# A change to a kernel

A Trainium2 kernel in raw Bass for eight cores. Each change is traced through the code before it is run; then its result is given, and at the end why.

## The inputs

From the reference program:

~~~python
D_MODEL = 1024
BATCH = 8
SEQ = 4096
DEPTH = 2
RET_HEADS = 4
RET_HEAD_DIM = D_MODEL // RET_HEADS
RET_WIDTH = RET_HEADS * RET_HEAD_DIM
RET_CHUNK = 128
ROPE_BASE = 10000.0
CONV_CH = D_MODEL
CONV_K = 3
SWA_HEAD_DIM = 64
SWA_Q_HEADS = D_MODEL // SWA_HEAD_DIM
SWA_KV_HEADS = SWA_Q_HEADS // 8
SWA_WIDTH = SWA_Q_HEADS * SWA_HEAD_DIM
SWA_WINDOW = 128
SWA_BLOCK = 128
N_BRANCH = 3
D_FF = 2816
MACARON_WEIGHT = 0.5
N_MOD = 9
EPS = 1e-6
RET_COLS = 4 * RET_WIDTH
CONV_COLS = 3 * CONV_CH
SWA_COLS = (SWA_Q_HEADS + 2 * SWA_KV_HEADS) * SWA_HEAD_DIM
GATE_COLS = N_BRANCH * D_MODEL
OFF_CONV = RET_COLS
OFF_SWA = OFF_CONV + CONV_COLS
OFF_GATE = OFF_SWA + SWA_COLS
IN_COLS = OFF_GATE + GATE_COLS
kernel_name = 'hybrid_retention_shortconv_swa_macaron'
def setup_inputs(seed: int = 0) -> dict:
    key = jax.random.key(seed)
    ks = jax.random.split(key, 24)
    f32 = jnp.float32
    def nrm(k, shape, scale):
        return jax.random.normal(k, shape, f32) * scale
    def gain(k, shape):
        return 1.0 + 0.05 * jax.random.normal(k, shape, f32)
    Dm = D_MODEL
    return {
        'x': nrm(ks[0], (BATCH, SEQ, Dm), 1.0),
        'c': nrm(ks[1], (BATCH, Dm), 1.0),
        'ada_w': nrm(ks[2], (DEPTH, Dm, N_MOD * Dm), 0.5 * Dm ** -0.5),
        'ada_b': nrm(ks[3], (DEPTH, N_MOD * Dm), 0.02),
        'ffn1_norm': gain(ks[4], (DEPTH, Dm)),
        'ffn1_w1': nrm(ks[5], (DEPTH, Dm, D_FF), Dm ** -0.5),
        'ffn1_w3': nrm(ks[6], (DEPTH, Dm, D_FF), Dm ** -0.5),
        'ffn1_w2': nrm(ks[7], (DEPTH, D_FF, Dm), D_FF ** -0.5),
        'mix_norm': gain(ks[8], (DEPTH, Dm)),
        'w_in': nrm(ks[9], (DEPTH, Dm, IN_COLS), Dm ** -0.5),
        'conv_w': nrm(ks[10], (DEPTH, CONV_K, CONV_CH), CONV_K ** -0.5),
        'swa_sinks': nrm(ks[11], (DEPTH, SWA_Q_HEADS), 1.0),
        'p_ret': nrm(ks[12], (DEPTH, RET_WIDTH, Dm), RET_WIDTH ** -0.5),
        'p_conv': nrm(ks[13], (DEPTH, CONV_CH, Dm), CONV_CH ** -0.5),
        'p_swa': nrm(ks[14], (DEPTH, SWA_WIDTH, Dm), SWA_WIDTH ** -0.5),
        'w_out': nrm(ks[15], (DEPTH, Dm, Dm), Dm ** -0.5),
        'ffn2_norm': gain(ks[16], (DEPTH, Dm)),
        'ffn2_w1': nrm(ks[17], (DEPTH, Dm, D_FF), Dm ** -0.5),
        'ffn2_w3': nrm(ks[18], (DEPTH, Dm, D_FF), Dm ** -0.5),
        'ffn2_w2': nrm(ks[19], (DEPTH, D_FF, Dm), D_FF ** -0.5),
        'final_norm': gain(ks[20], (Dm,)),
    }
~~~

## The kernel

This version passes the check below. Parts that the changes do not touch are left out, as marked.

~~~python
import contextlib
import numpy as np
import concourse.bass as bass
import concourse.mybir as mybir
from concourse.bass_utils import run_bass_kernel_spmd
F32 = mybir.dt.float32
BF16 = mybir.dt.bfloat16
I32 = mybir.dt.int32
AF = mybir.ActivationFunctionType
ALU = mybir.AluOpType
AX = mybir.AxisListType
D = 1024
SEQ = 4096
NCORE = 8
DEPTH = 2
TT = 512
DFF = 2816
NBLK = DFF // 128
RET_H = 4
EPS = 1e-6
IN_COLS = 11520
OFF_CONV = 4096
OFF_SWA = OFF_CONV + 3072
OFF_GATE = OFF_SWA + 1280
NW = 6
NTF = 11
NTB = 8
NCF = 521
NCB = 512
U_ADA = 36
U_F13 = 22
U_F2 = 16
U_IN = 45
U_P = 16
class Sched:
    ENGS = ("pe", "act", "dve", "pool", "sp")
    HOP = 0.15
    def __init__(self, nc):
        self.nc = nc
        self.ops = {e: [] for e in self.ENGS}
        self.last_w = {}
        self.readers = {}
        self.chan_n = {}
        self.chan_last = {}
        self.clk = dict.fromkeys(self.ENGS, 0.0)
        self.dma_clk = 0.0
        self.fin = {}
        self.made = {}
        self.busy = {}
        self.pe_us = 0.0
    def _collect(self, reads, writes):
        deps = {}
        for r in reads:
            t = self.last_w.get(r)
            assert t is not None, r
            deps[t] = True
        for w in writes:
            t = self.last_w.get(w)
            if t is not None and t not in deps:
# ... lines 60 to 63 left out
        return deps
    def _commit(self, token, key, reads, writes, end):
        self.fin[token] = end
        for r in reads:
            self.readers.setdefault(r, {})[key] = token
            self.busy[r] = max(self.busy.get(r, 0.0), end)
        for w in writes:
            self.last_w[w] = token
            self.readers[w] = {}
            self.made[w] = end
            self.busy[w] = end
    def op(self, eng, fn, reads=(), writes=(), us=0.0):
        deps = self._collect(reads, writes)
        idx = len(self.ops[eng])
        token = ("c", eng, idx)
        self.ops[eng].append(dict(fn=fn, deps=deps, kind="c"))
        start = max([self.clk[eng]] + [self.fin[t] + (self.HOP if t[0] == "d" or t[1] != eng else 0.0) for t in deps])
        self.clk[eng] = start + us
        if eng == "pe":
            self.pe_us += us
        self._commit(token, eng, reads, writes, start + us)
        return token
    def dma(self, q, fn, reads=(), writes=(), chan=None, nbytes=0):
        deps = self._collect(reads, writes)
        prev = self.chan_last.get(chan)
        if prev is not None:
            deps.setdefault(prev, True)
        k = self.chan_n.get(chan, 0) + 1
        self.chan_n[chan] = k
        token = ("d", chan, k)
        self.chan_last[chan] = token
        self.ops[q].append(dict(fn=fn, deps=deps, kind="d", chan=chan))
        start = max([self.clk[q]] + [self.fin[t] + self.HOP for t in deps])
        self.clk[q] = start + (0.6 if q == "pool" else 0.1)
        self.dma_clk = max(self.dma_clk, start + 1.0) + nbytes / 300e3
        self._commit(token, ("d", chan), reads, writes, self.dma_clk + 1.0)
        return token
    def emit(self, final_tokens=()):
        nc = self.nc
        need = {e: set() for e in self.ENGS}
        for e in self.ENGS:
            for o in self.ops[e]:
                for t, raw in o["deps"].items():
                    if t[0] == "c":
                        if t[1] == e and e == "pe":
                            continue
                        need[t[1]].add(t[2])
        for t in final_tokens:
            if t[0] == "c":
                need[t[1]].add(t[2])
# ... lines 114 to 121 left out
        sem_e = {e: es.enter_context(nc.semaphore("s_" + e)) for e in ("pe", "act", "dve", "pool")}
        sem_c = {ch: es.enter_context(nc.semaphore("d_%d" % i)) for i, ch in enumerate(self.chan_n)}
        handles = {"pe": nc.tensor, "act": nc.scalar, "dve": nc.vector, "pool": nc.gpsimd, "sp": nc.sync}
        self.nwaits = 0
        def run_stream(e, extra_final=False):
            h = handles[e]
            known = {}
            for i, o in enumerate(self.ops[e]):
# ... lines 130 to 144 left out
                if o["kind"] == "d":
                    ins.then_inc(sem_c[o["chan"]], 16)
                elif (e, i) in vals:
                    ins.then_inc(sem_e[e], 1)
# ... lines 149 to 156 left out
            def _(x):
                run_stream("sp", extra_final=True)
            @block.tensor
            def _(x):
                run_stream("pe")
            @block.scalar
            def _(x):
                run_stream("act")
            @block.vector
            def _(x):
                run_stream("dve")
            @block.gpsimd
            def _(x):
                run_stream("pool")
        es.close()
def _pack_stationary(W, col_chunks, rowperm=None):
    if rowperm is not None:
        W = W[rowperm]
    out = np.empty((len(col_chunks), 128, 8, 128), np.float32)
    Wr = W.reshape(8, 128, W.shape[1])
    for c, cols in enumerate(col_chunks):
        if isinstance(cols, slice):
            blk = Wr[:, :, cols]
        else:
            blk = Wr[:, :, cols]
        out[c] = blk.transpose(1, 0, 2)
    return out
def _pair_units(chunks):
    n2 = chunks.shape[0]
    assert n2 % 2 == 0
    u = chunks.reshape(n2 // 2, 2, 128, 8, 128).transpose(0, 2, 1, 3, 4)
    return u.reshape(n2 // 2 * 128, 2048)
def _sl(a, n=128):
    return slice(a, a + n)
def _swa_q_cols(c):
    return np.concatenate([OFF_SWA + c * 64 + np.arange(64), OFF_SWA + (c + 8) * 64 + np.arange(64)])
_SWA_ROWPERM = np.array([(kc + 8 * (p // 64)) * 64 + p % 64 for kc in range(8) for p in range(128)])
def _layer_units_in(w_in):
    units = []
    for hd in range(RET_H):
        base = hd * 256
# ... lines 198 to 205 left out
    for c2 in range(4):
        ch = _pack_stationary(w_in, [_sl(OFF_CONV + (2 * c2) * 128), _sl(OFF_CONV + (2 * c2 + 1) * 128)])
        units.append(_pair_units(ch))
    for c2 in range(4):
# ... lines 210 to 214 left out
        for c2 in range(4):
# ... lines 216 to 219 left out
    return u
def _sq_units(W, rowperm=None):
    ch = _pack_stationary(W, [_sl(c * 128) for c in range(8)], rowperm)
    return _pair_units(ch)
def _ffn13_units(w1, w3):
    a = w1.reshape(8, 128, NBLK, 128).transpose(2, 1, 0, 3)
    b = w3.reshape(8, 128, NBLK, 128).transpose(2, 1, 0, 3)
    u = np.stack([a, b], axis=2)
    return np.ascontiguousarray(u).reshape(NBLK * 128, 2048)
def _ffn2_units(w2):
    a = w2.reshape(NBLK, 128, 8, 128).transpose(2, 1, 0, 3)
    a = a.reshape(8, 128, 2, 11, 128).transpose(0, 2, 1, 3, 4)
    return np.ascontiguousarray(a).reshape(16 * 128, 1408)
def _ada_units(ada_w):
    ch = ada_w.reshape(8, 128, 72, 128).transpose(2, 1, 0, 3)
    return _pair_units(np.ascontiguousarray(ch))
def _fm(v):
    return np.ascontiguousarray(v.reshape(-1, 128).T)
def _const_tables(seq):
    h = np.arange(RET_H, dtype=np.float64)
    gam = 1.0 - np.exp2(-5.0 - h)
    i = np.arange(128, dtype=np.float64)
    rel = i[None, :] - i[:, None]
    intra = np.where(rel[None] >= 0, gam[:, None, None] ** -(i[None, :, None] + 1.0), 0.0)
    xi = gam[None, :] ** (i[:, None] + 1.0)
    zeta = gam[None, :] ** (127.0 - i[:, None])
    cd = [float(np.float32(g ** 128)) for g in gam]
    cF = np.zeros((128, NCF), np.float32)
    cF[:, 0:512] = intra.transpose(1, 0, 2).reshape(128, 512)
    cF[:, 512] = EPS
    cF[:, 513:517] = zeta
    cF[:, 517:521] = 4.0 * EPS / (xi * xi)
    cB = np.zeros((128, NCB), np.float32)
    cB[:, 0:128] = np.eye(128)
    cB[:, 128:256] = 1.0
    j = np.arange(128)[:, None]
    ii = np.arange(128)[None, :]
    cB[:, 256:384] = j > ii
    cB[:, 384:512] = j <= ii
    inv = np.power(np.float32(10000.0), -np.linspace(0.0, 1.0, 128, dtype=np.float32)).astype(np.float32)
    ang = (np.arange(seq, dtype=np.float32)[:, None] * inv[None, :]).astype(np.float32)
    rope = np.stack([np.cos(ang.astype(np.float64)).T, np.sin(ang.astype(np.float64)).T], axis=1).astype(np.float32)
    return cF, cB, np.ascontiguousarray(rope), cd
class Bufs:
    def __init__(self, S, kind, tiles):
        self.S, self.kind, self.tiles = S, kind, tiles
        self.idle = list(range(len(tiles)))
    def get(self):
        i = min(self.idle, key=lambda j: self.S.busy.get((self.kind, j), 0.0))
        self.idle.remove(i)
        return self.tiles[i], (self.kind, i)
    def put(self, *keys):
        for k in keys:
            assert k[0] == self.kind and k[1] not in self.idle
            self.idle.append(k[1])
def together(S, *streams):
    live = [[g, 0.0] for g in streams]
    while live:
        now = S.clk["pe"]
        e = min(live, key=lambda x: max(x[1], now))
        try:
            e[1] = next(e[0])
        except StopIteration:
            live.remove(e)
        if live:
            yield min(x[1] for x in live)
def in_turn(*streams):
    for g in streams:
        yield from g
def side_by_side(S, *streams):
    live = [[g, 0.0, 0.0, total] for g, total in streams]
    while live:
        now = S.clk["pe"]
        ready = [x for x in live if x[1] <= now]
        e = min(ready, key=lambda x: x[2] / x[3]) if ready else min(live, key=lambda x: x[1])
        before = S.pe_us
        try:
            e[1] = next(e[0])
        except StopIteration:
            live.remove(e)
        e[2] += S.pe_us - before
def build_program(seq=SEQ, depth=DEPTH):
    ntiles = seq // TT
    L = depth
    cd = _const_tables(128)[3]
    nc = bass.Bass("TRN2", target_bir_lowering=False, dynamic_dma_scratch_size=4096)
    xT = nc.dram_tensor("xT", [128, 8, seq], F32, kind="ExternalInput").ap()
    cTd = nc.dram_tensor("cT", [128, 8], F32, kind="ExternalInput").ap()
    vecsd = nc.dram_tensor("vecs", [128, L * 128 + 8], F32, kind="ExternalInput").ap()
    cFd = nc.dram_tensor("cF", [128, NCF], F32, kind="ExternalInput").ap()
    cBd = nc.dram_tensor("cB", [128, NCB], F32, kind="ExternalInput").ap()
    roped = nc.dram_tensor("rope", [128, 2, seq], F32, kind="ExternalInput").ap()
    w_ada = nc.dram_tensor("w_ada", [L * U_ADA * 128, 2048], F32, kind="ExternalInput").ap()
    w_f13 = nc.dram_tensor("w_f13", [L * 2 * U_F13 * 128, 2048], F32, kind="ExternalInput").ap()
    w_f2 = nc.dram_tensor("w_f2", [L * 2 * U_F2 * 128, 1408], F32, kind="ExternalInput").ap()
    w_in = nc.dram_tensor("w_in", [L * U_IN * 128, 2048], F32, kind="ExternalInput").ap()
    w_p = nc.dram_tensor("w_p", [L * U_P * 128, 2048], F32, kind="ExternalInput").ap()
    b_f13 = nc.dram_tensor("b_f13", [L * 2 * U_F13 * 128, 2048], BF16, kind="Internal").ap()
    b_f2 = nc.dram_tensor("b_f2", [L * 2 * U_F2 * 128, 1408], BF16, kind="Internal").ap()
    b_in = nc.dram_tensor("b_in", [L * U_IN * 128, 2048], BF16, kind="Internal").ap()
    b_p = nc.dram_tensor("b_p", [L * U_P * 128, 2048], BF16, kind="Internal").ap()
    W13, W2, WIN, WP = ("f13", w_f13, b_f13), ("f2", w_f2, b_f2), ("in", w_in, b_in), ("p", w_p, b_p)
    oT = nc.dram_tensor("oT", [128, 8, seq], F32, kind="ExternalOutput").ap()
    S = Sched(nc)
    A = nc.alloc_sbuf_tensor
    hT = [A("hT%d" % i, [128, 8, TT], F32) for i in range(2)]
    uT = [A("uT%d" % i, [128, 8, TT], BF16) for i in range(2)]
    act = A("act", [128, NBLK, TT], BF16)
    ya = A("ya", [128, 8, TT], BF16)
    yb = A("yb", [128, 8, TT], BF16)
    yc = A("yc", [128, 8, TT], BF16)
    qk = A("qk", [128, 8, TT], BF16)
    gS = [A("gS%d" % i, [128, 2, TT], BF16) for i in range(2)]
    vtok = [A("vtok%d" % i, [128, 4, 256], BF16) for i in range(2)]
    ktok = [A("ktok%d" % i, [128, 4, 256], BF16) for i in range(2)]
# ... lines 335 to 338 left out
    ropeS = A("ropeS", [128, 2, TT], F32)
# ... lines 340 to 363 left out
    PS = Bufs(S, "ps", [nc.alloc_psum_tensor("ps%d" % i, [128, 512], F32) for i in range(8)])
    TF = Bufs(S, "tf", [A("tF%d" % i, [128, TT], F32) for i in range(NTF)])
    TB = Bufs(S, "tb", [A("tB%d" % i, [128, TT], BF16) for i in range(NTB)])
    WB = Bufs(S, "wb", [A("wb%d" % i, [128, 2048], BF16) for i in range(NW)])
    def rdy(*keys):
        return max(S.made.get(k, 0.0) for k in keys)
    def mm(out, lhsT, rhs, start, stop, reads, writes, n=512):
        S.op("pe", lambda: nc.tensor.matmul(out, lhsT=lhsT, rhs=rhs, start=start, stop=stop), reads, writes, max(n, 64) / 2400 + 0.003)
    def tpose(out, in_, reads, writes):
        S.op("pe", lambda: nc.tensor.transpose(out=out, in_=in_, identity=ident), reads, writes, 0.065)
    def actv(out, in_, func, reads, writes, n=512, **kw):
        S.op("act", lambda: nc.scalar.activation(out=out, in_=in_, func=func, **kw), reads, writes, 0.2 + n / 1200)
    def tt(out, a, b, op, reads, writes, n=512, eng="dve"):
        h = nc.vector if eng == "dve" else nc.gpsimd
        S.op(eng, lambda: h.tensor_tensor(out=out, in0=a, in1=b, op=op), reads, writes, 0.16 + n / 960 if eng == "dve" else 0.3 + n / 500)
    def stt(out, a, s, b, op0, op1, reads, writes, n=512):
        S.op("dve", lambda: nc.vector.scalar_tensor_tensor(out=out, in0=a, scalar=s, in1=b, op0=op0, op1=op1), reads, writes, 0.2 + n / 960)
    def ts(out, a, s1, s2, op0, op1, reads, writes, n=8):
        kw = {} if s2 is None else dict(op1=op1)
        S.op("dve", lambda: nc.vector.tensor_scalar(out=out, in0=a, scalar1=s1, scalar2=s2, op0=op0, **kw), reads, writes, 0.1 + n / 960)
    def pcopy(out, in_, reads, writes, n=8):
        S.op("pool", lambda: nc.gpsimd.tensor_copy(out, in_), reads, writes, 0.2 + n / 900)
    unwritten = []
    cached = set()
    def write_back(leave):
        while len(unwritten) > leave:
            src, sk, dst, dk, nb = unwritten.pop(0)
            S.dma("sp", lambda src=src, dst=dst: nc.sync.dma_start(out=dst, in_=src), [sk], [dk], ("back", sk[1]), nb)
    def wload(W, unit, ncols=2048, keep=True):
        name, wide, half = W
        t, k = WB.get()
        while any(u[1] == k for u in unwritten):
            write_back(len(unwritten) - 1)
        r0 = unit * 128
        dk = ("dram", name, unit)
        if dk in cached:
            src = half[r0:r0 + 128, 0:ncols]
            S.dma("sp", lambda: nc.sync.dma_start(out=t[:, 0:ncols], in_=src), [dk], [k], ("wb", k[1]), 256 * ncols)
        else:
            src = wide[r0:r0 + 128, 0:ncols]
            S.dma("pool", lambda: nc.gpsimd.dma_start(out=t[:, 0:ncols], in_=src), [], [k], ("cast", k[1]), 512 * ncols)
            if keep:
                cached.add(dk)
                unwritten.append((t[:, 0:ncols], k, half[r0:r0 + 128, 0:ncols], dk, 256 * ncols))
        write_back(2)
        return t, k
    def proj(w, wk, o, rhs, rkeys, p, pk):
        for kc in range(8):
            mm(p[:], w[:, (o * 8 + kc) * 128:(o * 8 + kc + 1) * 128], rhs(kc), kc == 0, kc == 7, [wk, rkeys[kc]], [pk])
    S.dma("sp", lambda: nc.sync.dma_start(out=cF[:], in_=cFd), [], ["cF"], "c0", 4)
    S.dma("sp", lambda: nc.sync.dma_start(out=vecs[:], in_=vecsd), [], ["vecs"], "c1", 4)
    S.dma("sp", lambda: nc.sync.dma_start(out=cT[:], in_=cTd), [], ["cT"], "c2", 4)
    S.dma("pool", lambda: nc.gpsimd.dma_start(out=cB[:], in_=cBd), [], ["cB"], "c3", 4)
    actv(ctan[:], cT[:], AF.Tanh, ["cT"], ["ctan"], 8, scale=0.5)
    stt(ctan[:], ctan[:], 1.0, cT[:], ALU.add, ALU.mult, ["ctan", "cT"], ["ctan"], 8)
    ts(cact[:], ctan[:], 0.5, None, ALU.mult, ALU.bypass, ["ctan"], ["cact"])
    S.op("dve", lambda: nc.vector.memset(S32[:], 0.0), [], [("S32", i) for i in range(L * RET_H)], 4.5)
    S.op("dve", lambda: nc.vector.memset(convst[:], 0.0), [], [("cst", i) for i in range(L * 8)], 0.1)
    for l in range(L):
        S.op("dve", lambda l=l: nc.vector.memset(skT[l][:], 0.0), [], [("skT", l)], 0.8)
        S.op("dve", lambda l=l: nc.vector.memset(svt[l][:], 0.0), [], [("svt", l)], 0.8)
        actv(es[:, l, :], vecs[:, l * 128 + 120:l * 128 + 128], AF.Exp, ["vecs"], [("es", l)], 8)
    def ada(l, vectors):
        vb = l * 128
        for m in vectors:
            p, pk = PS.get()
            for u in range(4 * m, 4 * m + 4):
                w, wk = wload(("ada", w_ada, None), l * U_ADA + u, keep=False)
                for o in range(2):
                    for kc in range(8):
                        oc = 2 * u + o - 8 * m
                        mm(p[:, oc:oc + 1], w[:, (o * 8 + kc) * 128:(o * 8 + kc + 1) * 128], cact[:, kc:kc + 1], kc == 0, kc == 7, [wk, "cact"], [pk], 64)
                WB.put(wk)
                if u < 4 * m + 3:
                    yield 0.0
            tt(modv[:, l, 8 * m:8 * m + 8], p[:, 0:8], vecs[:, vb + 8 * m:vb + 8 * m + 8], ALU.add, [pk, "vecs"], [("mod", l, m)], 8)
            PS.put(pk)
            if m in (1, 4, 7):
                dst, nv = {1: (0, 72), 4: (2, 80), 7: (3, 88)}[m]
                stt(der[:, l, dst, :], modv[:, l, 8 * m:8 * m + 8], 1.0, vecs[:, vb + nv:vb + nv + 8], ALU.add, ALU.mult, [("mod", l, m), "vecs"], [("der", l, dst)], 8)
            elif m in (2, 5, 8):
                dst, f = {2: (1, 0.25), 5: (5, 0.5), 8: (4, 0.25)}[m]
                ts(der[:, l, dst, :], modv[:, l, 8 * m:8 * m + 8], f, None, ALU.mult, ALU.bypass, [("mod", l, m)], [("der", l, dst)])
            yield 0.0
    class Squares:
        def __init__(self, par):
            self.par, self.acc = par, None
        def add(self, kc):
            h, hk = hT[self.par][:, kc, :], ("h", self.par, kc)
            if kc == 0:
                self.acc = TF.get()
                actv(self.acc[0][:], h, AF.Square, [hk], [self.acc[1]])
            elif kc < 7:
                q, qk_ = TF.get()
                actv(q[:], h, AF.Square, [hk], [qk_])
                a, ak = self.acc
                if kc == 6:
                    self.accb = TB.get()
                    tt(self.accb[0][:], a[:], q[:], ALU.add, [ak, qk_], [self.accb[1]], eng="pool")
                    TF.put(ak)
                else:
                    tt(a[:], a[:], q[:], ALU.add, [ak, qk_], [ak], eng="pool")
                TF.put(qk_)
            else:
                self.last = TB.get()
                actv(self.last[0][:], h, AF.Square, [hk], [self.last[1]])
        def rstd(self):
            p, pk = PS.get()
            mm(p[:], ones_b128, self.accb[0][:], True, False, ["cB", self.accb[1]], [pk])
            mm(p[:], ones_b128, self.last[0][:], False, True, ["cB", self.last[1]], [pk])
            TB.put(self.accb[1], self.last[1])
            r, rk = TF.get()
            actv(r[:], p[:], AF.Ln, [pk, "cF"], [rk], scale=1.0 / D, bias=eps_ap)
            PS.put(pk)
            actv(r[:], r[:], AF.Exp, [rk], [rk], scale=-0.5)
            return r, rk
    def norm_to_u(sq, l, a_idx, sh_idx):
        par = sq.par
        yield rdy(sq.accb[1], sq.last[1])
        r, rk = sq.rstd()
        for kc in range(8):
            n, nk = TF.get()
            stt(n[:], hT[par][:, kc, :], der[:, l, a_idx, kc:kc + 1], r[:], ALU.mult, ALU.mult, [("h", par, kc), rk, ("der", l, a_idx)], [nk])
            actv(uT[par][:, kc, :], n[:], AF.Identity, [nk, ("mod", l, sh_idx)], [("u", par, kc)], bias=modv[:, l, 8 * sh_idx + kc:8 * sh_idx + kc + 1], scale=1.0)
            TF.put(nk)
        TF.put(rk)
    def u_of(par):
        return (lambda kc: uT[par][:, kc, :]), [("u", par, kc) for kc in range(8)]
    def ffn(par, l, which, gs_idx):
        rhs, uk = u_of(par)
        for blk in range(NBLK):
            yield rdy(uk[7]) - 1.5 if blk == 0 else 0.0
            w, wk = wload(W13, (l * 2 + which) * U_F13 + blk)
            pA, ak = PS.get()
            pB, bk = PS.get()
            proj(w, wk, 0, rhs, uk, pA, ak)
            proj(w, wk, 1, rhs, uk, pB, bk)
            WB.put(wk)
            t, tk = TF.get()
            actv(t[:], pA[:], AF.Tanh, [ak], [tk], scale=0.5)
            stt(t[:], t[:], 1.0, pA[:], ALU.add, ALU.mult, [tk, ak], [tk])
            tt(act[:, blk, :], pB[:], t[:], ALU.mult, [bk, tk], [("act", blk)])
            PS.put(ak, bk)
            TF.put(tk)
        sq = Squares(par)
        for oc in range(8):
            for half in range(2):
                yield rdy(("act", 21)) - 1.0 if oc == 0 and half == 1 else 0.0
                if half == 0:
                    pC, ck = PS.get()
                w, wk = wload(W2, (l * 2 + which) * U_F2 + oc * 2 + half, 1408)
                for j in range(11):
                    blk = half * 11 + j
                    mm(pC[:], w[:, j * 128:(j + 1) * 128], act[:, blk, :], blk == 0, blk == NBLK - 1, [wk, ("act", blk)], [ck])
                WB.put(wk)
            stt(hT[par][:, oc, :], pC[:], der[:, l, gs_idx, oc:oc + 1], hT[par][:, oc, :], ALU.mult, ALU.add, [ck, ("der", l, gs_idx), ("h", par, oc)], [("h", par, oc)])
            PS.put(ck)
            sq.add(oc)
        return sq
    def rope(pq, dst, dk, scale):
        t = [TF.get() for _ in range(4)]
        for (x, xk), src, tab in zip(t, (0, 1, 1, 0), (0, 1, 0, 1)):
            p, pk = pq[src]
            if scale is None:
                tt(x[:], p[:], ropeS[:, tab, :], ALU.mult, [pk, "rope"], [xk])
            else:
                stt(x[:], p[:], scale, ropeS[:, tab, :], ALU.mult, ALU.mult, [pk, "rope"], [xk])
        tt(dst[:, 0, :], t[0][0][:], t[1][0][:], ALU.subtract, [t[0][1], t[1][1]], [dk[0]])
        tt(dst[:, 1, :], t[2][0][:], t[3][0][:], ALU.add, [t[2][1], t[3][1]], [dk[1]])
        TF.put(*(x[1] for x in t))
    def ret_views(hd):
        s = hd % 2
        q, qkk = qk[:, 2 * s:2 * s + 2, :], [("qk", 2 * s), ("qk", 2 * s + 1)]
        k, kk = qk[:, 4 + 2 * s:6 + 2 * s, :], [("qk", 4 + 2 * s), ("qk", 5 + 2 * s)]
        return s, q, qkk, k, kk
    def ret_proj(par, l, hd):
        rhs, uk = u_of(par)
        s, q, qkk, k, kk = ret_views(hd)
        base = l * U_IN + hd * 4
        for part, (dst, dk, sc) in enumerate(((q, qkk, None), (k, kk, 1.0 / 16.0))):
            yield rdy(uk[7]) - 1.5
            w, wk = wload(WIN, base + part)
            pq = [PS.get(), PS.get()]
            for dc in range(2):
                proj(w, wk, dc, rhs, uk, *pq[dc])
            WB.put(wk)
            rope(pq, dst, dk, sc)
            PS.put(pq[0][1], pq[1][1])
        yield 0.0
        w, wk = wload(WIN, base + 3)
        for c2 in range(2):
            p, pk = PS.get()
            for cc in range(2):
                ch = 2 * c2 + cc
                for kc in range(8):
                    mm(p[:, cc * 256:(cc + 1) * 256], uT[par][:, kc, ch * 128:(ch + 1) * 128], w[:, kc * 256:(kc + 1) * 256], kc == 0, kc == 7, [wk, uk[kc]], [pk], 256)
            actv(vtok[s][:, 2 * c2:2 * c2 + 2, :], p[:], AF.Copy, [pk], [("vtok", s)])
            PS.put(pk)
        WB.put(wk)
        yield rdy(*kk)
        p, pk = PS.get()
        pb = p[:].bitcast(BF16)
        for ch in range(4):
            for dc in range(2):
                tpose(pb[:, ch * 256 + dc * 128:ch * 256 + (dc + 1) * 128], k[:, dc, ch * 128:(ch + 1) * 128], [kk[dc], "cB"], [pk])
        actv(ktok[s][:], pb, AF.Copy, [pk, "cF"], [("ktok", s)], 1024, scale=zeta(hd))
        PS.put(pk)
        yield 0.0
        w, wk = wload(WIN, base + 2)
        for dc in range(2):
            p, pk = PS.get()
            proj(w, wk, dc, rhs, uk, p, pk)
            t, tk = TF.get()
            actv(t[:], p[:], AF.Tanh, [pk], [tk], scale=0.5)
            stt(gS[s][:, dc, :], t[:], 1.0, p[:], ALU.add, ALU.mult, [tk, pk], [("gS", s)])
            PS.put(pk)
            TF.put(tk)
# ... lines 581 to 605 left out
        for c2 in range(2):
# ... lines 607 to 637 left out
    def retention(par, l):
        yield from ret_proj(par, l, 0)
        for hd in range(RET_H):
            if hd + 1 < RET_H:
                yield from together(S, ret_recur(l, hd), ret_proj(par, l, hd + 1))
            else:
                yield from ret_recur(l, hd)
    def conv(par, l):
        rhs, uk = u_of(par)
        vb = l * 128 + 96
        for c in range(8):
            yield rdy(uk[7]) - 1.5
            w, wk = wload(WIN, l * U_IN + 16 + c)
            pc, pck = PS.get()
            px, pxk = PS.get()
            proj(w, wk, 0, rhs, uk, pc, pck)
            proj(w, wk, 1, rhs, uk, px, pxk)
            WB.put(wk)
            a, ak = TF.get()
            actv(a[:], pc[:], AF.Copy, [pck], [ak])
            PS.put(pck)
            z, zk, ck = zb[c % 2], ("zb", c % 2), ("cst", l * 8 + c)
            pcopy(z[:, 0:2], convst[:, l * 8 + c, :], [ck], [zk])
            tt(z[:, 2:TT + 2], px[:], a[:], ALU.mult, [pxk, ak], [zk])
            PS.put(pxk)
            pcopy(convst[:, l * 8 + c, :], z[:, TT:TT + 2], [zk], [ck])
            actv(a[:], z[:, 0:TT], AF.Copy, [zk, "vecs"], [ak], scale=vecs[:, vb + c:vb + c + 1])
            for j in (1, 2):
                stt(a[:], z[:, j:TT + j], vecs[:, vb + 8 * j + c:vb + 8 * j + 1 + c], a[:], ALU.mult, ALU.add, [zk, "vecs", ak], [ak])
            yield 0.0
            if c % 2 == 0:
                wb_, wbk = wload(WIN, l * U_IN + 24 + c // 2)
            p, pk = PS.get()
            proj(wb_, wbk, c % 2, rhs, uk, p, pk)
            if c % 2 == 1:
                WB.put(wbk)
            tt(yb[:, c, :], p[:], a[:], ALU.mult, [pk, ak], [("yb", c)])
            PS.put(pk)
            TF.put(ak)
    def swa(par, l, t):
        rhs, uk = u_of(par)
        base = l * U_IN + 28
        for c2 in range(4):
            yield rdy(uk[7]) - 1.5
            w, wk = wload(WIN, base + c2)
            for o in range(2):
                p, pk = PS.get()
                proj(w, wk, o, rhs, uk, p, pk)
                actv(yc[:, 2 * c2 + o, :], p[:], AF.Copy, [pk], [("yc", 2 * c2 + o, n) for n in range(4)], scale=0.125)
                PS.put(pk)
            WB.put(wk)
        yield 0.0
        w, wk = wload(WIN, base + 4)
        p, pk = PS.get()
        proj(w, wk, 0, rhs, uk, p, pk)
        actv(skT[l][:, 128:128 + TT], p[:], AF.Copy, [pk], [("skT", l)])
        PS.put(pk)
        p, pk = PS.get()
        for ch in range(4):
            for kc in range(8):
                mm(p[:, ch * 128:(ch + 1) * 128], uT[par][:, kc, ch * 128:(ch + 1) * 128], w[:, (8 + kc) * 128:(9 + kc) * 128], kc == 0, kc == 7, [wk, uk[kc]], [pk], 160)
        WB.put(wk)
        actv(svt[l][:, 1:5, :], p[:], AF.Copy, [pk], [("svt", l)])
        PS.put(pk)
        for n in range(4):
# ... lines 703 to 705 left out
            for hg in range(2):
# ... lines 707 to 709 left out
                P = {}
# ... lines 711 to 738 left out
            for hg in range(2):
                o, ok = pO[hg]
                tt(yc[:, 4 * hg:4 * hg + 4, tok], o[:].rearrange("p (a b) -> p a b", a=4), den[:, hg, :].rearrange("p (a b) -> p a b", a=4), ALU.mult, [ok, ("den", hg)], [("yc", 4 * hg + i, n) for i in range(4)])
                PS.put(ok)
        pcopy(skT[l][:, 0:128], skT[l][:, TT:TT + 128], [("skT", l)], [("skT", l)], 128)
        pcopy(svt[l][:, 0, :], svt[l][:, 4, :], [("svt", l)], [("svt", l)], 128)
    def merge(par, l):
        rhs, uk = u_of(par)
        ys = ((ya, [[("ya", c)] for c in range(8)]), (yb, [[("yb", c)] for c in range(8)]), (yc, [[("yc", c, n) for n in range(4)] for c in range(8)]))
        for oc2 in range(4):
            m = [None, None]
            for b in range(3):
                wg, wgk = wload(WIN, l * U_IN + 33 + b * 4 + oc2)
                wp, wpk = wload(WP, l * U_P + b * 4 + oc2)
                y, yk = ys[b]
                for o in range(2):
                    oc = 2 * oc2 + o
                    yield rdy(*(k for c in yk for k in c)) - 1.7 if oc2 == 0 else 0.0
                    pg, pgk = PS.get()
                    pp, ppk = PS.get()
                    proj(wg, wgk, o, rhs, uk, pg, pgk)
                    for kc in range(8):
                        mm(pp[:], wp[:, (o * 8 + kc) * 128:(o * 8 + kc + 1) * 128], y[:, kc, :], kc == 0, kc == 7, [wpk] + yk[kc], [ppk])
                    x, xk = TF.get()
                    actv(x[:], pg[:], AF.Tanh, [pgk], [xk], scale=0.5)
                    PS.put(pgk)
                    stt(x[:], x[:], 1.0, pp[:], ALU.add, ALU.mult, [xk, ppk], [xk])
                    PS.put(ppk)
                    if b == 0:
                        m[o] = (x, xk)
                    elif b == 1:
                        tt(m[o][0][:], m[o][0][:], x[:], ALU.add, [m[o][1], xk], [m[o][1]], eng="pool")
                        TF.put(xk)
                    else:
                        tt(qk[:, oc, :], m[o][0][:], x[:], ALU.add, [m[o][1], xk], [("qk", oc)])
                        TF.put(xk, m[o][1])
                WB.put(wgk, wpk)
        sq = Squares(par)
        for oc in range(8):
            yield rdy(("qk", 7)) - 1.5 if oc == 0 else 0.0
            if oc % 2 == 0:
                w, wk = wload(WP, l * U_P + 12 + oc // 2)
            p, pk = PS.get()
            proj(w, wk, oc % 2, lambda kc: qk[:, kc, :], [("qk", kc) for kc in range(8)], p, pk)
            if oc % 2 == 1:
                WB.put(wk)
            stt(hT[par][:, oc, :], p[:], der[:, l, 5, oc:oc + 1], hT[par][:, oc, :], ALU.mult, ALU.add, [pk, ("der", l, 5), ("h", par, oc)], [("h", par, oc)])
            PS.put(pk)
            sq.add(oc)
        return sq
    last_sq = [None, None]
    out_tokens = []
    def mixer(par, l, t):
        S.dma("pool", lambda: nc.gpsimd.dma_start(out=ropeS[:], in_=roped[:, :, t * TT:(t + 1) * TT]), [], ["rope"], "rope", 512 * 1024)
        yield from together(S, retention(par, l), swa(par, l, t), conv(par, l))
        last_sq[par] = yield from merge(par, l)
    def load_x(par, t):
        sq = Squares(par)
        for half in range(2):
            ks = slice(4 * half, 4 * half + 4)
            S.dma("pool", lambda ks=ks: nc.gpsimd.dma_start(out=hT[par][:, ks, :], in_=xT[:, ks, t * TT:(t + 1) * TT]), [], [("h", par, kc) for kc in range(4 * half, 4 * half + 4)], ("x", par, half), 1024 * 1024)
        yield rdy(("h", par, 3))
        for kc in range(8):
            sq.add(kc)
        return sq
    def store(par, t):
        sq = last_sq[par]
        yield rdy(sq.accb[1], sq.last[1])
        r, rk = sq.rstd()
        of = act[:, 0:16, :].rearrange("p a b -> p (a b)").bitcast(F32)
        for kc in range(8):
            stt(of[:, kc * TT:(kc + 1) * TT], hT[par][:, kc, :], vecs[:, L * 128 + kc:L * 128 + kc + 1], r[:], ALU.mult, ALU.mult, [("h", par, kc), rk, "vecs"], [("act", 2 * kc), ("act", 2 * kc + 1)])
        TF.put(rk)
        out_tokens.append(S.dma("sp", lambda: nc.sync.dma_start(out=oT[:, :, t * TT:(t + 1) * TT], in_=of.rearrange("p (a b) -> p a b", a=8)), [("act", i) for i in range(16)], [], "o", 2048 * 1024))
    def first_ffn(par, t):
        sq = yield from load_x(par, t)
        yield from norm_to_u(sq, 0, 0, 0)
        sq = yield from ffn(par, 0, 0, 1)
        yield from norm_to_u(sq, 0, 2, 3)
    def between(par, l):
        yield from norm_to_u(last_sq[par], l, 3, 6)
        sq = yield from ffn(par, l, 1, 4)
        if l + 1 < L:
            yield from norm_to_u(sq, l + 1, 0, 0)
            sq = yield from ffn(par, l + 1, 0, 1)
            yield from norm_to_u(sq, l + 1, 2, 3)
        else:
            last_sq[par] = sq
    def last_ffn(par, t):
        yield from between(par, L - 1)
        yield from store(par, t)
        if t + 2 < ntiles:
            yield from first_ffn(par, t + 2)
    order = [(t + i, l) for t in range(0, ntiles, 2) for l in range(L) for i in range(2) if t + i < ntiles]
    def beside(i):
        t = order[i][0]
        other = 1 - t % 2
        if i == 0:
            return first_ffn(other, 1) if ntiles > 1 else None
        pt, pl = order[i - 1]
        if pt % 2 != other:
            return None
        return last_ffn(other, pt) if pl == L - 1 else between(other, pl)
    def drain(g):
        for _ in g:
            pass
    drain(ada(0, (1, 0)))
    side_by_side(S, (first_ffn(0, 0), 130.0), (ada(0, (2, 4, 3, 5)), 24.0))
    extra = {0: in_turn(ada(0, (7, 6, 8)), ada(1, (1, 0))), 1: ada(1, (2, 4, 3, 5)), 2: ada(1, (7, 6, 8))}
    for i, (t, l) in enumerate(order):
        streams = [(mixer(t % 2, l, t), 265.0), (beside(i), 118.0 if i == 0 else 236.0)]
        if i in extra:
            streams.append((extra[i], 24.0))
        side_by_side(S, *streams)
    t = order[-1][0]
    drain(last_ffn(t % 2, t))
    write_back(0)
    S.emit(final_tokens=out_tokens)
    return nc, S
def prepare_inputs(inputs, seq=SEQ, depth=DEPTH, ncore=NCORE):
    f = lambda k: np.asarray(inputs[k], dtype=np.float32)
    x = f("x")
    c = f("c")
    cF, cB, rope, _ = _const_tables(seq)
    L = depth
    w_ada = np.concatenate([_ada_units(f("ada_w")[l]) for l in range(L)], axis=0)
    w_f13 = np.concatenate([_ffn13_units(f(a)[l], f(b)[l]) for l in range(L) for (a, b) in (("ffn1_w1", "ffn1_w3"), ("ffn2_w1", "ffn2_w3"))], axis=0)
    w_f2 = np.concatenate([_ffn2_units(f(a)[l]) for l in range(L) for a in ("ffn1_w2", "ffn2_w2")], axis=0)
    w_in = np.concatenate([_layer_units_in(f("w_in")[l]) for l in range(L)], axis=0)
    w_p = np.concatenate([np.concatenate([_sq_units(f("p_ret")[l]), _sq_units(f("p_conv")[l]), _sq_units(f("p_swa")[l], _SWA_ROWPERM),
                                          _sq_units(f("w_out")[l])], axis=0) for l in range(L)], axis=0)
    vecs = np.zeros((128, L * 128 + 8), np.float32)
    for l in range(L):
        vb = l * 128
        vecs[:, vb:vb + 72] = _fm(f("ada_b")[l])
        vecs[:, vb + 72:vb + 80] = _fm(f("ffn1_norm")[l])
        vecs[:, vb + 80:vb + 88] = _fm(f("mix_norm")[l])
        vecs[:, vb + 88:vb + 96] = _fm(f("ffn2_norm")[l])
        cw = f("conv_w")[l]
        for j in range(3):
            vecs[:, vb + 96 + j * 8:vb + 104 + j * 8] = _fm(cw[j])
        sk = f("swa_sinks")[l]
        for cc in range(8):
            vecs[0:64, vb + 120 + cc] = sk[cc]
            vecs[64:128, vb + 120 + cc] = sk[cc + 8]
    vecs[:, L * 128:L * 128 + 8] = _fm(f("final_norm"))
    shared = dict(vecs=vecs, cF=cF, cB=cB, rope=rope, w_ada=w_ada, w_f13=w_f13, w_f2=w_f2, w_in=w_in, w_p=w_p)
    in_maps = []
    for b in range(ncore):
        m = dict(shared)
        m["xT"] = np.ascontiguousarray(x[b, :seq].T.reshape(8, 128, seq).transpose(1, 0, 2))
        m["cT"] = _fm(c[b])
        in_maps.append(m)
    return in_maps
def kernel(**inputs):
    in_maps = prepare_inputs(inputs)
    nc, _ = build_program()
    res = run_bass_kernel_spmd(nc, in_maps, core_ids=list(range(NCORE)))
    out = np.empty((NCORE, SEQ, D), np.float32)
    for b in range(NCORE):
        o = np.asarray(res.results[b]["oT"])
        out[b] = o.transpose(2, 1, 0).reshape(SEQ, D)
    return out
~~~

## The check

Each version is built for the chip and then run in the instruction-level simulator with its race detector on. The run must end, and the outputs must be finite and agree with the reference within bounds. A version can fail by a data race, a semaphore race, a deadlock, NaN or inf, wrong values, a read of memory that it has not written, or a refusal by the build. The simulator fills memory that was never written with NaN and refuses most reads of bytes that still belong to an earlier tile. The race detector takes semaphore waits and drains, with what follows from them, as order. Queue order serves between TensorE's matmuls and transposes, except in the row-tile case below; on another engine it does not order a compute instruction's write after an earlier compute instruction's read, whatever the distance. It also counts as data races, when nothing orders them, two engines on one PSUM bank and 32-partition quadrant, reads included; two matmuls from different row tiles of one tiling mode into one bank and quadrant; and two Pool instructions in which different Q7 cores both read or both write the same 16 partitions, the cores being counted from each operand's start partition. A wait on an engine's compute instruction covers its earlier compute instructions. Most reads of SBUF or PSUM bytes last written under another tensor's name are refused, padding included.

## Change 1, to the kernel above

~~~diff
--- before.py
+++ after.py
@@ -25,6 +25,7 @@
 NW = 6
 NTF = 11
 NTB = 8
+AHEAD = 16
 NCF = 521
 NCB = 512
 U_ADA = 36
@@ -43,7 +44,7 @@
         self.chan_n = {}
         self.chan_last = {}
         self.clk = dict.fromkeys(self.ENGS, 0.0)
-        self.dma_clk = 0.0
+        self.dma_clk = dict.fromkeys(self.ENGS, 0.0)
         self.fin = {}
         self.made = {}
         self.busy = {}
@@ -94,9 +95,9 @@
         self.chan_last[chan] = token
         self.ops[q].append(dict(fn=fn, deps=deps, kind="d", chan=chan))
         start = max([self.clk[q]] + [self.fin[t] + self.HOP for t in deps])
-        self.clk[q] = start + (0.6 if q == "pool" else 0.1)
-        self.dma_clk = max(self.dma_clk, start + 1.0) + nbytes / 300e3
-        self._commit(token, ("d", chan), reads, writes, self.dma_clk + 1.0)
+        self.clk[q] = start + {"pool": 0.6, "act": 0.6, "sp": 1.7}[q]
+        self.dma_clk[q] = max(self.dma_clk[q], start + 1.0) + nbytes / 300e3
+        self._commit(token, ("d", chan), reads, writes, self.dma_clk[q] + 1.0)
         return token
     def emit(self, final_tokens=()):
         nc = self.nc
@@ -298,7 +299,7 @@
         except StopIteration:
             live.remove(e)
         e[2] += S.pe_us - before
-def build_program(seq=SEQ, depth=DEPTH):
+def emit_program(plan, seq, depth):
     ntiles = seq // TT
     L = depth
     cd = _const_tables(128)[3]
@@ -314,11 +315,12 @@
     w_f2 = nc.dram_tensor("w_f2", [L * 2 * U_F2 * 128, 1408], F32, kind="ExternalInput").ap()
     w_in = nc.dram_tensor("w_in", [L * U_IN * 128, 2048], F32, kind="ExternalInput").ap()
     w_p = nc.dram_tensor("w_p", [L * U_P * 128, 2048], F32, kind="ExternalInput").ap()
+    b_ada = nc.dram_tensor("b_ada", [L * U_ADA * 128, 2048], BF16, kind="Internal").ap()
     b_f13 = nc.dram_tensor("b_f13", [L * 2 * U_F13 * 128, 2048], BF16, kind="Internal").ap()
     b_f2 = nc.dram_tensor("b_f2", [L * 2 * U_F2 * 128, 1408], BF16, kind="Internal").ap()
     b_in = nc.dram_tensor("b_in", [L * U_IN * 128, 2048], BF16, kind="Internal").ap()
     b_p = nc.dram_tensor("b_p", [L * U_P * 128, 2048], BF16, kind="Internal").ap()
-    W13, W2, WIN, WP = ("f13", w_f13, b_f13), ("f2", w_f2, b_f2), ("in", w_in, b_in), ("p", w_p, b_p)
+    weights = {"ada": (w_ada, b_ada), "f13": (w_f13, b_f13), "f2": (w_f2, b_f2), "in": (w_in, b_in), "p": (w_p, b_p)}
     oT = nc.dram_tensor("oT", [128, 8, seq], F32, kind="ExternalOutput").ap()
     S = Sched(nc)
     A = nc.alloc_sbuf_tensor
@@ -383,29 +385,33 @@
         S.op("dve", lambda: nc.vector.tensor_scalar(out=out, in0=a, scalar1=s1, scalar2=s2, op0=op0, **kw), reads, writes, 0.1 + n / 960)
     def pcopy(out, in_, reads, writes, n=8):
         S.op("pool", lambda: nc.gpsimd.tensor_copy(out, in_), reads, writes, 0.2 + n / 900)
-    unwritten = []
-    cached = set()
-    def write_back(leave):
-        while len(unwritten) > leave:
-            src, sk, dst, dk, nb = unwritten.pop(0)
-            S.dma("sp", lambda src=src, dst=dst: nc.sync.dma_start(out=dst, in_=src), [sk], [dk], ("back", sk[1]), nb)
-    def wload(W, unit, ncols=2048, keep=True):
-        name, wide, half = W
+    order = []
+    seen = set()
+    cast = {}
+    def cast_to(n):
+        while len(cast) < min(n, len(plan)):
+            name, unit, ncols = plan[len(cast)]
+            wide, half = weights[name]
+            r0 = unit * 128
+            chan = ("cast", len(cast) % AHEAD)
+            S.dma("pool", lambda: nc.gpsimd.dma_start(out=half[r0:r0 + 128, 0:ncols], in_=wide[r0:r0 + 128, 0:ncols]), [], [("dram", name, unit)], chan, 512 * ncols)
+            cast[name, unit] = len(cast)
+    def wload(name, unit, ncols=2048, direct=False):
         t, k = WB.get()
-        while any(u[1] == k for u in unwritten):
-            write_back(len(unwritten) - 1)
+        wide, half = weights[name]
         r0 = unit * 128
-        dk = ("dram", name, unit)
-        if dk in cached:
-            src = half[r0:r0 + 128, 0:ncols]
-            S.dma("sp", lambda: nc.sync.dma_start(out=t[:, 0:ncols], in_=src), [dk], [k], ("wb", k[1]), 256 * ncols)
-        else:
-            src = wide[r0:r0 + 128, 0:ncols]
-            S.dma("pool", lambda: nc.gpsimd.dma_start(out=t[:, 0:ncols], in_=src), [], [k], ("cast", k[1]), 512 * ncols)
-            if keep:
-                cached.add(dk)
-                unwritten.append((t[:, 0:ncols], k, half[r0:r0 + 128, 0:ncols], dk, 256 * ncols))
-        write_back(2)
+        if direct:
+            S.dma("pool", lambda: nc.gpsimd.dma_start(out=t[:, 0:ncols], in_=wide[r0:r0 + 128, 0:ncols]), [], [k], ("wide", k[1]), 512 * ncols)
+            return t, k
+        if (name, unit) not in seen:
+            seen.add((name, unit))
+            order.append((name, unit, ncols))
+            if plan is None:
+                S.dma("pool", lambda: None, [], [("dram", name, unit)], "plan")
+            else:
+                cast_to(plan.index((name, unit, ncols)) + 1)
+                cast_to(len(order) + AHEAD)
+        S.dma("sp", lambda: nc.sync.dma_start(out=t[:, 0:ncols], in_=half[r0:r0 + 128, 0:ncols]), [("dram", name, unit)], [k], ("wb", k[1]), 256 * ncols)
         return t, k
     def proj(w, wk, o, rhs, rkeys, p, pk):
         for kc in range(8):
@@ -423,12 +429,12 @@
         S.op("dve", lambda l=l: nc.vector.memset(skT[l][:], 0.0), [], [("skT", l)], 0.8)
         S.op("dve", lambda l=l: nc.vector.memset(svt[l][:], 0.0), [], [("svt", l)], 0.8)
         actv(es[:, l, :], vecs[:, l * 128 + 120:l * 128 + 128], AF.Exp, ["vecs"], [("es", l)], 8)
-    def ada(l, vectors):
+    def ada(l, vectors, direct=False):
         vb = l * 128
         for m in vectors:
             p, pk = PS.get()
             for u in range(4 * m, 4 * m + 4):
-                w, wk = wload(("ada", w_ada, None), l * U_ADA + u, keep=False)
+                w, wk = wload("ada", l * U_ADA + u, direct=direct)
                 for o in range(2):
                     for kc in range(8):
                         oc = 2 * u + o - 8 * m
@@ -493,7 +499,7 @@
         rhs, uk = u_of(par)
         for blk in range(NBLK):
             yield rdy(uk[7]) - 1.5 if blk == 0 else 0.0
-            w, wk = wload(W13, (l * 2 + which) * U_F13 + blk)
+            w, wk = wload("f13", (l * 2 + which) * U_F13 + blk)
             pA, ak = PS.get()
             pB, bk = PS.get()
             proj(w, wk, 0, rhs, uk, pA, ak)
@@ -511,7 +517,7 @@
                 yield rdy(("act", 21)) - 1.0 if oc == 0 and half == 1 else 0.0
                 if half == 0:
                     pC, ck = PS.get()
-                w, wk = wload(W2, (l * 2 + which) * U_F2 + oc * 2 + half, 1408)
+                w, wk = wload("f2", (l * 2 + which) * U_F2 + oc * 2 + half, 1408)
                 for j in range(11):
                     blk = half * 11 + j
                     mm(pC[:], w[:, j * 128:(j + 1) * 128], act[:, blk, :], blk == 0, blk == NBLK - 1, [wk, ("act", blk)], [ck])
@@ -542,7 +548,7 @@
         base = l * U_IN + hd * 4
         for part, (dst, dk, sc) in enumerate(((q, qkk, None), (k, kk, 1.0 / 16.0))):
             yield rdy(uk[7]) - 1.5
-            w, wk = wload(WIN, base + part)
+            w, wk = wload("in", base + part)
             pq = [PS.get(), PS.get()]
             for dc in range(2):
                 proj(w, wk, dc, rhs, uk, *pq[dc])
@@ -550,7 +556,7 @@
             rope(pq, dst, dk, sc)
             PS.put(pq[0][1], pq[1][1])
         yield 0.0
-        w, wk = wload(WIN, base + 3)
+        w, wk = wload("in", base + 3)
         for c2 in range(2):
             p, pk = PS.get()
             for cc in range(2):
@@ -569,7 +575,7 @@
         actv(ktok[s][:], pb, AF.Copy, [pk, "cF"], [("ktok", s)], 1024, scale=zeta(hd))
         PS.put(pk)
         yield 0.0
-        w, wk = wload(WIN, base + 2)
+        w, wk = wload("in", base + 2)
         for dc in range(2):
             p, pk = PS.get()
             proj(w, wk, dc, rhs, uk, p, pk)
@@ -647,7 +653,7 @@
         vb = l * 128 + 96
         for c in range(8):
             yield rdy(uk[7]) - 1.5
-            w, wk = wload(WIN, l * U_IN + 16 + c)
+            w, wk = wload("in", l * U_IN + 16 + c)
             pc, pck = PS.get()
             px, pxk = PS.get()
             proj(w, wk, 0, rhs, uk, pc, pck)
@@ -666,7 +672,7 @@
                 stt(a[:], z[:, j:TT + j], vecs[:, vb + 8 * j + c:vb + 8 * j + 1 + c], a[:], ALU.mult, ALU.add, [zk, "vecs", ak], [ak])
             yield 0.0
             if c % 2 == 0:
-                wb_, wbk = wload(WIN, l * U_IN + 24 + c // 2)
+                wb_, wbk = wload("in", l * U_IN + 24 + c // 2)
             p, pk = PS.get()
             proj(wb_, wbk, c % 2, rhs, uk, p, pk)
             if c % 2 == 1:
@@ -679,7 +685,7 @@
         base = l * U_IN + 28
         for c2 in range(4):
             yield rdy(uk[7]) - 1.5
-            w, wk = wload(WIN, base + c2)
+            w, wk = wload("in", base + c2)
             for o in range(2):
                 p, pk = PS.get()
                 proj(w, wk, o, rhs, uk, p, pk)
@@ -687,7 +693,7 @@
                 PS.put(pk)
             WB.put(wk)
         yield 0.0
-        w, wk = wload(WIN, base + 4)
+        w, wk = wload("in", base + 4)
         p, pk = PS.get()
         proj(w, wk, 0, rhs, uk, p, pk)
         actv(skT[l][:, 128:128 + TT], p[:], AF.Copy, [pk], [("skT", l)])
@@ -748,8 +754,8 @@
         for oc2 in range(4):
             m = [None, None]
             for b in range(3):
-                wg, wgk = wload(WIN, l * U_IN + 33 + b * 4 + oc2)
-                wp, wpk = wload(WP, l * U_P + b * 4 + oc2)
+                wg, wgk = wload("in", l * U_IN + 33 + b * 4 + oc2)
+                wp, wpk = wload("p", l * U_P + b * 4 + oc2)
                 y, yk = ys[b]
                 for o in range(2):
                     oc = 2 * oc2 + o
@@ -777,7 +783,7 @@
         for oc in range(8):
             yield rdy(("qk", 7)) - 1.5 if oc == 0 else 0.0
             if oc % 2 == 0:
-                w, wk = wload(WP, l * U_P + 12 + oc // 2)
+                w, wk = wload("p", l * U_P + 12 + oc // 2)
             p, pk = PS.get()
             proj(w, wk, oc % 2, lambda kc: qk[:, kc, :], [("qk", kc) for kc in range(8)], p, pk)
             if oc % 2 == 1:
@@ -789,14 +795,14 @@
     last_sq = [None, None]
     out_tokens = []
     def mixer(par, l, t):
-        S.dma("pool", lambda: nc.gpsimd.dma_start(out=ropeS[:], in_=roped[:, :, t * TT:(t + 1) * TT]), [], ["rope"], "rope", 512 * 1024)
+        S.dma("sp", lambda: nc.sync.dma_start(out=ropeS[:], in_=roped[:, :, t * TT:(t + 1) * TT]), [], ["rope"], "rope", 512 * 1024)
         yield from together(S, retention(par, l), swa(par, l, t), conv(par, l))
         last_sq[par] = yield from merge(par, l)
     def load_x(par, t):
         sq = Squares(par)
         for half in range(2):
             ks = slice(4 * half, 4 * half + 4)
-            S.dma("pool", lambda ks=ks: nc.gpsimd.dma_start(out=hT[par][:, ks, :], in_=xT[:, ks, t * TT:(t + 1) * TT]), [], [("h", par, kc) for kc in range(4 * half, 4 * half + 4)], ("x", par, half), 1024 * 1024)
+            S.dma("act", lambda ks=ks: nc.scalar.dma_start(out=hT[par][:, ks, :], in_=xT[:, ks, t * TT:(t + 1) * TT]), [], [("h", par, kc) for kc in range(4 * half, 4 * half + 4)], ("x", par, half), 1024 * 1024)
         yield rdy(("h", par, 3))
         for kc in range(8):
             sq.add(kc)
@@ -809,7 +815,8 @@
         for kc in range(8):
             stt(of[:, kc * TT:(kc + 1) * TT], hT[par][:, kc, :], vecs[:, L * 128 + kc:L * 128 + kc + 1], r[:], ALU.mult, ALU.mult, [("h", par, kc), rk, "vecs"], [("act", 2 * kc), ("act", 2 * kc + 1)])
         TF.put(rk)
-        out_tokens.append(S.dma("sp", lambda: nc.sync.dma_start(out=oT[:, :, t * TT:(t + 1) * TT], in_=of.rearrange("p (a b) -> p a b", a=8)), [("act", i) for i in range(16)], [], "o", 2048 * 1024))
+        yield rdy(("act", 15)) + 0.5
+        out_tokens.append(S.dma("act", lambda: nc.scalar.dma_start(out=oT[:, :, t * TT:(t + 1) * TT], in_=of.rearrange("p (a b) -> p a b", a=8)), [("act", i) for i in range(16)], [], "o", 2048 * 1024))
     def first_ffn(par, t):
         sq = yield from load_x(par, t)
         yield from norm_to_u(sq, 0, 0, 0)
@@ -829,32 +836,35 @@
         yield from store(par, t)
         if t + 2 < ntiles:
             yield from first_ffn(par, t + 2)
-    order = [(t + i, l) for t in range(0, ntiles, 2) for l in range(L) for i in range(2) if t + i < ntiles]
+    rounds = [(t + i, l) for t in range(0, ntiles, 2) for l in range(L) for i in range(2) if t + i < ntiles]
     def beside(i):
-        t = order[i][0]
+        t = rounds[i][0]
         other = 1 - t % 2
         if i == 0:
             return first_ffn(other, 1) if ntiles > 1 else None
-        pt, pl = order[i - 1]
+        pt, pl = rounds[i - 1]
         if pt % 2 != other:
             return None
         return last_ffn(other, pt) if pl == L - 1 else between(other, pl)
     def drain(g):
         for _ in g:
             pass
-    drain(ada(0, (1, 0)))
-    side_by_side(S, (first_ffn(0, 0), 130.0), (ada(0, (2, 4, 3, 5)), 24.0))
+    drain(ada(0, (1, 0), True))
+    side_by_side(S, (first_ffn(0, 0), 130.0), (ada(0, (2, 4, 3, 5), True), 24.0))
     extra = {0: in_turn(ada(0, (7, 6, 8)), ada(1, (1, 0))), 1: ada(1, (2, 4, 3, 5)), 2: ada(1, (7, 6, 8))}
-    for i, (t, l) in enumerate(order):
+    for i, (t, l) in enumerate(rounds):
         streams = [(mixer(t % 2, l, t), 265.0), (beside(i), 118.0 if i == 0 else 236.0)]
         if i in extra:
             streams.append((extra[i], 24.0))
         side_by_side(S, *streams)
-    t = order[-1][0]
+    t = rounds[-1][0]
     drain(last_ffn(t % 2, t))
-    write_back(0)
-    S.emit(final_tokens=out_tokens)
-    return nc, S
+    if plan is not None:
+        S.emit(final_tokens=out_tokens)
+    return nc, S, order
+def build_program(seq=SEQ, depth=DEPTH):
+    plan = emit_program(None, seq, depth)[2]
+    return emit_program(plan, seq, depth)[:2]
 def prepare_inputs(inputs, seq=SEQ, depth=DEPTH, ncore=NCORE):
     f = lambda k: np.asarray(inputs[k], dtype=np.float32)
     x = f("x")
~~~

### Trace

1. The diff, hunk by hunk.
   - `AHEAD = 16` is a new constant.
   - `dma_clk` becomes a dict per queue, and the issue costs change. Both are model times only.
   - `build_program` becomes `emit_program(plan, seq, depth)`.
   - `b_ada` is added, a BF16 DRAM tensor `[L*36*128, 2048]`, and the tuples W13 and so on become the dict `weights`.
   - `write_back`, `unwritten` and `cached` go. `cast_to` arrives, a DRAM to DRAM cast on the pool queue with channels `("cast", 0..15)`. `wload` now loads from `half` on sp, or from `wide` on pool when `direct`.
   - `ada` takes `direct`, and all `wload` call sites change their arguments.
   - The rope load moves pool to sp, `load_x` pool to act, and the output store sp to act with an extra yield.
   - The list `order` is renamed `rounds`. The program is emitted twice, first with `plan=None` and then with the recorded order.

2. Cost model. `self.dma_clk[q]` is keyed by ENGS, and q is one of "pool", "act", "sp". The issue-cost dict has exactly those three keys, so there is no KeyError. The waits in the stream still come from `deps`; the clocks steer only which generator runs next.

3. First pass. With `plan is None`, each first use calls `S.dma("pool", lambda: None, [], [("dram", name, unit)], "plan")`. That commits a token, so the sp load's `assert t is not None, r` holds. `emit` is skipped by `if plan is not None`, so the None lambdas never run. `order` is returned. It begins after `ada(0, (1, 0), True)`, whose loads are direct and never reach `order.append`. The stream beside `first_ffn` is direct as well. The first recorded units are therefore `("f13", 0, 2048)`, `("f13", 1, 2048)`, up to `("f13", 21, 2048)`, since `ffn(par, 0, 0, 1)` has l=0 and which=0. Then come the f2 units at 1408 columns.

4. Second pass, index arithmetic. At the first non-direct load, `plan.index(("f13", 0, 2048)) + 1` is 1. `cast_to(1)` runs its loop once, with `len(cast)` at 0: chan ("cast", 0), r0 = 0. The body ends with `cast[name, unit] = len(cast)`, which makes the dict length 1, so the loop stops. Next is `cast_to(len(order) + AHEAD)` = `cast_to(17)`. It loops for `len(cast)` = 1 through 16, which is 16 trips in one call, on channels 1, 2, ... 15, 0.

5. Question: which rows do those 16 DMAs write? The line is `S.dma("pool", lambda: nc.gpsimd.dma_start(out=half[r0:r0 + 128, 0:ncols], in_=wide[r0:r0 + 128, 0:ncols]), ...)`. The lambda has no default arguments. `half`, `wide`, `r0` and `ncols` are locals of this one call of `cast_to`, and the while loop rebinds them. `S.dma` does not call fn; it stores it through `self.ops[q].append(dict(fn=fn, deps=deps, kind="d", chan=chan))`. The streams are produced at `S.emit`, after the whole program is recorded. Every lambda made in a call thus sees the values of that call's final trip.
   For `cast_to(17)` the final trip has `plan[16]` = ("f13", 16, 2048), so r0 = 2048. All 16 stored casts become `b_f13[2048:2176, 0:2048] <- w_f13[2048:2176, 0:2048]`. Other loops that build deferred DMAs bind the value, as with `lambda ks=ks` in `load_x`; this one does not.

6. Are these 16 writes ordered? Their reads are `[]`, and their write keys are the distinct names ("dram","f13",1) ... ("dram","f13",16), so `_collect` finds no previous writer or reader for any of them. Lines of `_collect` are left out, but the printed part keys by name, and the names have no history. The other dependency is `prev = self.chan_last.get(chan)`. Channels 1 to 15 are new and give none. Channel 0 gives the 16th a wait on cast 0, which wrote rows 0 to 127. So casts of channels 1 to 15 carry no wait on each other, and all write rows 2048..2175 of `b_f13`. The Trainium skill's DMA page says two DMAs on the same engine or queue are not ordered and that only the completion semaphore orders them. The bytes written are equal, but they are still overlapping DRAM writes with nothing between them. This is an unordered write pair on every schedule.

7. Consequence for the readers. The sp load of unit 1 has `[("dram", name, unit)]`, the token of channel 1, and its own lambda reads `half[128:256]`. The lambda in `wload` closes over locals of a single call, with no loop, so its rows are right. Nothing wrote `b_f13` rows 128..2047, which are units 1 to 15. Those loads read never-written DRAM. This comes after the wait on channel 1's completion, later than the issue of casts 1 and 2 on pool.

8. Later trips. At the second new unit `len(order)` = 2, and `cast_to(18)` makes one trip, whose closure is right: unit 17 at r0 = 2176, channel 1, waiting on the earlier channel 1 DMA. In steady state it is one trip per call. At the end `min(n, len(plan))` caps it. If second-pass order runs past the window, the `plan.index` call could make several trips and repeat the fault, but the verdict does not need it.

9. Direct loads. `S.dma("pool", lambda: ... t[:, 0:ncols] ... wide[...])` is created once per call and uses key k, which has the readers' history of the slot. Channel ("wide", k[1]) and channel ("wb", k[1]) are separate semaphores on one slot, and the order between them goes through last_w and readers of k. A cast issued from gpsimd is what the DMA page requires. No fault shows.

10. Moved DMAs. The rope load on sp is F32 to F32 with key "rope", which keeps its readers' waits. `load_x` on act is F32 to F32, with parameters par and t fixed per generator and `ks=ks` bound. The store from act reads `("act", 0..15)`, and later writers of act take the DMA token as a reader. `of` and t are per-generator locals. HWDGE from ACT and SP is legal without a cast. `emit` is partly left out, but semaphores are made per entry of `chan_n`. No new SBUF is allocated.

11. Semaphore count. The new cast channels number 16, with at most 6 each for "wide" and "wb"; the six "back" and the old six "cast" channels go. The total stays well under 256.

12. Weighing. The riskiest new access is the cast's DRAM destination, and it fails. Two faults have one cause, and both are certain. The overlapping writes to `b_f13[2048:2176]` are met first, since casts 1 and 2 stand next to each other in the pool queue. The reads of unwritten rows 128..2047 follow a wait on one of those casts. The forecast is a data race in DRAM, with the unwritten read (or its NaN) as the second candidate, should the detector let equal-queue writes through.

Verdict before the run: it fails with a data race (chance of passing: 3 in 100).

### Result

The version failed with a data race.

~~~text
RaceCondition: Single-core race (core 0)
WRITE(b_f13) without proper synchronization with prior op WRITE(b_f13) that updates d_13 to 16, but this WRITE only waited on d_13 >= 0. Both are SDMA packets (numbered per (queue, engine) ring, over the whole run, in the order their producers registered them): prior is packets on SWDGE queue 0 (qPoolDynamic) engines 0,1,2,3,4,5,6,7,8,9,10,11,12,13,14,15 (#13 on engine 0); current is packets on SWDGE queue 0 (qPoolDynamic) engines 0,1,2,3,4,5,6,7,8,9,10,11,12,13,14,15 (#14 on engine 0): same ring (engine 0), but no packet from #13 up to (not including) #14 carries DMB or WB, and a bit on the l [cut]
Prior Instruction I-80781 :  PL DMACopy out=[dt.bfloat16@b_f13_set+4194304:[[16384, 16], [1, 16384]]] in=[dt.float32@w_f13_set+4194304:[[16384, 16], [1, 16384]]] queue=qPoolDynamic mode=Copy oob_is_err=True cce_op=AluOpType.bypass single_packet=False ant_dge_precooked=False  update:S[d_13]+=16
Current Instruction I-80782 :  PL DMACopy out=[dt.bfloat16@b_f13_set+4194304:[[16384, 16], [1, 16384]]] in=[dt.float32@w_f13_set+4194304:[[16384, 16], [1, 16384]]] queue=qPoolDynamic mode=Copy oob_is_err=True cce_op=AluOpType.bypass single_packet=False ant_dge_precooked=False  update:S[d_14]+=16
~~~

## Trying a fix

Step 5 found this late binding. I-80781 (d_13) and I-80782 (d_14) are casts 1 and 2; both print offset 4194304 = 2048 * 2048, unit 16's. Each stored lambda in `cast_to` must bind its own trip's tensors, row and width. The message is cut.

~~~diff
--- before.py
+++ after.py
@@ -395,5 +395,5 @@
             r0 = unit * 128
             chan = ("cast", len(cast) % AHEAD)
-            S.dma("pool", lambda: nc.gpsimd.dma_start(out=half[r0:r0 + 128, 0:ncols], in_=wide[r0:r0 + 128, 0:ncols]), [], [("dram", name, unit)], chan, 512 * ncols)
+            S.dma("pool", lambda half=half, wide=wide, r0=r0, ncols=ncols: nc.gpsimd.dma_start(out=half[r0:r0 + 128, 0:ncols], in_=wide[r0:r0 + 128, 0:ncols]), [], [("dram", name, unit)], chan, 512 * ncols)
             cast[name, unit] = len(cast)
     def wload(name, unit, ncols=2048, direct=False):
~~~

Each cast now writes its own 128 rows, so neighbouring casts are disjoint and every sp load reads rows its token covers. A channel's next cast waits for its previous one, which also orders the semaphore counts. The patch adds no buffer or channel. The remaining risk is a fault hidden so far in the moved DMAs, the shared `wb` slots or the left-out lines of `emit`; that looks small. Chance of passing: 90 in 100.

The patched version passed the check.

The run confirms that binding the four loop values per trip cures the fault: each cast writes its own rows, no wait is added, and neither the casts' overlap nor any part of the change is given up. No other printed loop needs the same mend. The pass covers the whole patched version in the simulator; it was not run on a chip, and the moved rope, x and output DMAs were not tested alone.

## Why change 1 failed

The deciding rule is Python's: a closure reads a loop's locals when it is called, and `self.ops[q]` keeps `fn` until `S.emit`. The Trainium skill's DMA page adds that a shared engine or queue does not order the writes of two DMAs, so writes recorded under distinct keys must address distinct bytes unless some other dependency, such as a shared channel, orders them. Before the change each load's lambda belonged to its own call of `wload`, and the loop in `write_back` bound `src=src, dst=dst`.

On a chip the racing writes carry equal bytes. The same fault would still do harm, because rows 128 to 2047 of `b_f13` are never cast and the loads of units 1 to 15 read them as weights (not run).

The trace in hindsight. Step 5 decided it, and step 6 added the missing waits. The message's common offset and its adjacent instructions bear out both. Step 2 is false in one clause, without effect on the verdict: the clocks do not steer only which generator runs next, since they also feed `S.busy`, by which `Bufs.get` picks the buffer. The patched version settles the doubts of steps 8 to 11 for the simulator: the later `cast_to` calls, the direct loads, the moved rope, x and output DMAs, and the semaphore count. The message of the failing run reports the write race and says nothing of the unwritten rows of step 7. Steps 6 and 10 touched the left-out parts of `_collect` and `emit`; step 6 needed only the printed keys, and step 10 leaned on the printed `sem_c` line.

To carry over. When a DMA moves into a loop whose lambdas run only at a later emit, check that every loop local in the lambda is bound per trip, and compare the rows it will really address with the key recorded for its dependencies.
